# A change to a kernel

A Trainium2 kernel in raw Bass. Each change is traced through the code before it is run; then its result is given, and at the end why.

## The inputs

From the reference program:

~~~python
D_MODEL = 1024
BATCH = 1
SEQ = 512
DEPTH = 2
GRID_W = 64
CTX_LEN = 256
N_MOD = 9
D_FF = 2752
EPS = 1e-6
ATTN_HEADS = 4
Q_LORA = 256
KV_LORA = 128
NOPE_DIM = 128
ROPE_DIM = 64
AXIS_FREQS = ROPE_DIM // 4
V_DIM = 128
ATTN_WIDTH = ATTN_HEADS * V_DIM
ROPE_BASE = 10000.0
SM_SCALE = (NOPE_DIM + ROPE_DIM) ** -0.5
Q_BLOCK = 128
MLSTM_HEADS = 4
MLSTM_DH = 128
MLSTM_WIDTH = MLSTM_HEADS * MLSTM_DH
MLSTM_CHUNK = 64
CONV_K = 3
N_GATES = 4 * MLSTM_HEADS
IN_SIZES = (Q_LORA, KV_LORA, ROPE_DIM, 2 * MLSTM_WIDTH, MLSTM_WIDTH, MLSTM_WIDTH, N_GATES)
D_IN = Q_LORA + KV_LORA + ROPE_DIM + 4 * MLSTM_WIDTH + N_GATES
MIX_WIDTH = ATTN_WIDTH + MLSTM_WIDTH
kernel_name = 'hybrid_mla_mlstm_dit_block'
_drawn_inputs = setup_inputs
def setup_inputs(seed: int = 0) -> dict:
    key = jax.random.key(seed)
    ks = jax.random.split(key, 26)
    f32 = jnp.float32
    L, D = DEPTH, D_MODEL
    def nrm(k, shape, fan):
        return jax.random.normal(k, shape, f32) * (fan ** -0.5)
    def gain(k, shape):
        return 1.0 + 0.05 * jax.random.normal(k, shape, f32)
    i_bias = 0.1 * jax.random.normal(ks[20], (L, 2, MLSTM_HEADS), f32)
    f_bias = jnp.linspace(3.0, 6.0, MLSTM_HEADS, dtype=f32) + 0.1 * jax.random.normal(ks[21], (L, 2, MLSTM_HEADS), f32)
    return {
        'x': jax.random.normal(ks[0], (BATCH, SEQ, D), f32),
        'c': jax.random.normal(ks[1], (BATCH, D), f32),
        'ctx': jax.random.normal(ks[2], (BATCH, CTX_LEN, D), f32),
        'c_ctx': jax.random.normal(ks[3], (D,), f32),
        'w_mod': 0.5 * nrm(ks[4], (L, D, N_MOD * D), D),
        'b_mod': 0.02 * jax.random.normal(ks[5], (L, N_MOD * D), f32),
        'norm_pre': gain(ks[6], (L, 3, D)),
        'norm_post': gain(ks[7], (L, 3, D)),
        'ffn_w_gate': nrm(ks[8], (L, 2, D, D_FF), D),
        'ffn_w_up': nrm(ks[9], (L, 2, D, D_FF), D),
        'ffn_w_down': nrm(ks[10], (L, 2, D_FF, D), D_FF),
        'w_in': nrm(ks[11], (L, D, D_IN), D),
        'q_norm': gain(ks[12], (L, Q_LORA)),
        'w_uq': nrm(ks[13], (L, Q_LORA, ATTN_HEADS * (NOPE_DIM + ROPE_DIM)), Q_LORA),
        'kv_norm': gain(ks[14], (L, KV_LORA)),
        'w_ukv': nrm(ks[15], (L, KV_LORA, ATTN_HEADS * (NOPE_DIM + V_DIM)), KV_LORA),
        'attn_out_norm': gain(ks[16], (L, ATTN_WIDTH)),
        'conv_w': nrm(ks[17], (L, CONV_K, 2 * MLSTM_WIDTH), CONV_K),
        'conv_b': 0.02 * jax.random.normal(ks[18], (L, 2 * MLSTM_WIDTH), f32),
        'gate_b': jnp.stack([i_bias, f_bias], axis=2).reshape(L, 4, MLSTM_HEADS),
        'mlstm_norm': gain(ks[19], (L, MLSTM_WIDTH)),
        'w_out': nrm(ks[22], (L, MIX_WIDTH, D), MIX_WIDTH),
    }
def setup_inputs(seed=0):
    import zlib
    import numpy as np
    out = dict(_drawn_inputs(seed))
    spreads = {}
    factors = {'q_norm': 8.0,
     'kv_norm': 3.548,
     'attn_out_norm': 3.681,
     'conv_b': 8.0,
     'mlstm_norm': 3.385}
    for name, (base, spread) in spreads.items():
        noise = np.random.default_rng([zlib.crc32(name.encode()), seed]).standard_normal(out[name].shape)
        drawn = base * np.exp(spread * noise) if base else spread * noise
        out[name] = __import__('jax').numpy.asarray(drawn.astype(out[name].dtype))
    for name, factor in factors.items():
        out[name] = (out[name] * factor).astype(out[name].dtype)
    return out
~~~

## The kernel

This version passes the check below. Parts that the changes do not touch are left out, as marked.

~~~python
from contextlib import ExitStack
import functools
import numpy as np
import concourse.bass as bass
from concourse import mybir
F32 = mybir.dt.float32
F32R = mybir.dt.float32r
ALU = mybir.AluOpType
ACT = mybir.ActivationFunctionType
AX = mybir.AxisListType
P = 128
D = 1024
KD = D // P
SEQ = 512
# ... lines 15 to 41 left out
GROUPS = [(0, 5), (4, 5), (9, 5), (14, 7)]
# ... lines 43 to 45 left out
def classical_groups(l, j): return {(0, 0): 2, (L - 1, 1): len(GROUPS)}.get((l, j), 1)
def has_sevens(l, j): return classical_groups(l, j) < len(GROUPS)
RAW, CONV, MODR, MODR0 = 4, 2, 2, 6
HW = 384
# ... lines 50 to 64 left out
C_N = C_SIN + T
# ... lines 66 to 106 left out
    return full_halves(l) if (sub, post) in ((0, 0), (0, 1), (1, 0)) else out_halves(l)
def segments(start, width):
    out = []
    if start < CTX:
        out.append((start, min(width, CTX - start), 1))
    if start + width > CTX:
        a = max(start, CTX)
        out.append((a, start + width - a, 0))
# ... lines 115 to 134 left out
def tile_units(t):
    for l in range(L):
        i = t - mix_tile0(l)
        if 0 <= i < MIX_TILES:
# ... lines 139 to 142 left out
            return {UKN_TILE: 2 * HEADS, UVA_TILE: NT, UQN_TILE: 2 * HEADS, UQR_TILE: 4}.get(i, 2)
# ... lines 144 to 168 left out
    before = strassen_tile(t - 2)
# ... lines 170 to 223 left out
        for sub in range(3):
# ... lines 225 to 228 left out
def split_from(t): return 0 if fore_no(t) is None else FORE
# ... lines 230 to 233 left out
        for sub in range(3):
# ... lines 235 to 285 left out
    return FIRST[eng] if (l, sub) == (0, 0) else LEAD[eng]
def after(l, sub):
    return (l, sub + 1) if sub < 2 else (l + 1, 0)
def has_next(cur):
    return cur[0] < L
def norm_orders():
    sq, mean = {}, {}
    def walk(steps, prev, cur):
        for kind, *at in steps:
            if kind == "mean":
                mean[(prev if at[0] else cur) + tuple(at)] = len(mean)
            if kind == "ysq":
                sq[prev + (1, 1, at[0])] = len(sq)
            if kind == "xsq":
                for kk in (at[1], at[1] + 1):
                    sq[cur + (0, at[0], kk)] = len(sq)
    walk(FIRST_STATS, None, (0, 0))
    for l in range(L):
        for sub in range(3):
            walk(lead_steps(l, sub, "ACT"), None if (l, sub) == (0, 0) else (l, sub - 1) if sub else (l - 1, 2),
                 (l, sub))
            for k in range(KD):
                sq[l, sub, 1, 0, k] = len(sq)
            walk(tail_steps(l, sub, "ACT"), (l, sub), after(l, sub))
    return sq, mean
# ... lines 311 to 318 stand in the diff
MOD0 = 4
MOD_FREE = 8
UP, DOWN = 0, 1
MOD_AT = {
    (0, 0): {(0, UP): [2, 2, 2, 2, 0, 0], (0, DOWN): [0, 2, 2, 2, 2, 2, 2, 2], (1, UP): [2, 4, 2, 2, 2, 4, 2, 4, 2, 2],
             (1, DOWN): [2, 2, 0, 2, 2, 2, 2, 2], (2, UP): [2, 2, 2, 2, 2], (2, DOWN): [2, 2, 2, 2, 2, 2, 2, 0],
             (3, UP): [2, 2, 2, 2, 2, 0, 0]},
    (0, 1): {(0, UP): [2, 2, 2, 2, 0, 0], (0, DOWN): [0, 0, 0, 2, 2, 2, 2, 0], (1, UP): [2, 2, 2, 2, 2],
             (1, DOWN): [2, 2, 2, 2, 2, 2, 2, 0], (2, UP): [2, 2, 2, 2, 2], (2, DOWN): [2, 2, 2, 2, 2, 2, 2, 0],
             (3, UP): [2, 2, 2, 2, 0, 0, 0]},
    (1, 1): {(0, UP): [2, 2, 2, 2, 0, 0], (1, UP): [2, 2, 2, 2, 0, 0, 0, 0, 0, 0]},
}
MOD_AT[1, 0] = MOD_AT[0, 1]
def streams_of(u): return 1 if u >= MOD_UNITS + 10 else 2
def mod_steps(m): return sum(2 * streams_of(MOD0 + i // 4) for i in range(m)) + MOD_FREE
def mod_pieces(l, j, g, phase, step):
    at = 0
    for f in range(2 * l + j + 1):
        plan = MOD_AT.get((f // 2, f % 2), {})
        for gg in range(len(GROUPS)):
            for ph in (UP, DOWN):
                for st, n in enumerate(plan.get((gg, ph), [])):
                    if (f, gg, ph, st) == (2 * l + j, g, phase, step):
                        return [(MOD0 + (at + i) // 8, (at + i) % 8) for i in range(n)]
# ... lines 343 to 380 left out
def hybrid_backbone_kernel(nc, x, c, ctx_in, c_ctx, w_mod, b_mod, norm_pre, norm_post, ffn_w_gate, ffn_w_up,
# ... lines 382 to 384 left out
    with stack:
# ... lines 386 to 413 left out
        pair2 = [scr[:, 6], scr[:, 5]]
# ... lines 415 to 424 left out
        with ExitStack() as s:
# ... lines 426 to 433 left out
            tA = sb("tA", [P, 2, KD // 2, HW], F32R, s)
# ... lines 435 to 441 left out
            tF = overlay("tF", [P, 3, KD // 2, HW])
            yF = sb("yF", [P, KD, T], F32, s)
# ... lines 444 to 497 left out
        tsum_done, thi_done, tlo_done = sem("tsum_done"), sem("thi_done"), sem("tlo_done")
# ... lines 499 to 506 left out
        whi_done, wlo_done, unit_done = sem("whi_done"), sem("wlo_done"), sem("unit_done")
        silu_done, amul_done, ahi_done, alo_done, yadd_done = (
            sem(n) for n in ("silu_done", "amul_done", "ahi_done", "alo_done", "yadd_done"))
# ... lines 510 to 512 left out
        sq_done, stat_mm, std_done, inv_done, rstd_done = (
            sem(n) for n in ("sq_done", "stat_mm", "std_done", "inv_done", "rstd_done"))
# ... lines 515 to 689 left out
                assert t == mix_tile0(l) + MIX_TILES
            sp.dma_start(cst[:], consts[:, 0:C_PERS]).then_inc(cst_in, 16)
            sp.dma_start(xstage[:, 0:NTC], ctx_in[0].rearrange("(t p) d -> p t d", p=P)).then_inc(x_in, 16)
            sp.dma_start(xstage[:, NTC:NT], x[0].rearrange("(t p) d -> p t d", p=P)).then_inc(x_in, 16)
            w = w_mod[0].rearrange("(k p) n -> p k n", p=P)
            for m in range(4 * MOD0):
                if m >= MODR0:
                    sp.wait_ge(mod0_used, m - MODR0 + 1)
                j = m % 4
                sp.dma_start(modw0[:, m % MODR0], w[:, 2 * j:2 * j + 2, m // 4 * 512:(m // 4 + 1) * 512]).then_inc(
                    mod0_in[m % MODR0], 16)
            for l in range(L):
                ffn(l, 0)
                mixer(l)
                ffn(l, 1)
            for n in range(2):
                sp.wait_ge(oev, 2 * (n + 1))
                sp.dma_start(out[0, n * P:(n + 1) * P, :], ostage[:, n]).then_inc(o_out[0], 16)
            for i in range(4):
                at = slice(i % 2 * 512, (i % 2 + 1) * 512)
                sp.wait_ge(fin_out, i + 1)
                sp.dma_start(out[0, (2 + i // 2) * P:(3 + i // 2) * P, at], xtok[:, i // 2, at]).then_inc(o_out[1], 16)
            sp.wait_ge(o_out[0], 16 * 2)
            sp.wait_ge(o_out[1], 16 * 4)
# ... lines 714 to 720 stand in the diff
                pool.wait_ge(sq_done, SQ_AT[l, sub, post, n, k] + 1)
                if k > 1:
                    pool.wait_ge(acc_done, ADD_AT[l, sub, post, n, k - 1] + 1)
                pool.tensor_tensor(acc[post][:, 0:w], acc[post][:, 0:w], sq2[i % NSQ][:, 0:w], ALU.add
                                   ).then_inc(acc_done, 1)
            def next_lo(t, width=KD * P):
                if t + CONV < ALL_TILES and split_by_pool(t + 2):
                    cs, slot = t % 2, (t + 2) % RAW
                    pool.wait_ge(whi_done, splits_before(t + 2) + 1)
                    pool.wait_ge(wlo_done, splits_before(t + 2) + RAW)
                    at = slice(split_from(t + 2), width)
                    pool.tensor_tensor(wsp[:, cs, 1, at], raw[:, slot, at],
                                       wsp[:, cs, 0, at].bitcast(F32), ALU.subtract).then_inc(wlo_done, 1)
            def first_rows_lo(t):
                pool.wait_ge(fore_hi, fore_no(t) + 1)
                pool.tensor_tensor(wsp[:, t % 2, 1, 0:FORE], raw[:, t % RAW, 0:FORE],
                                   wsp[:, t % 2, 0, 0:FORE].bitcast(F32), ALU.subtract).then_inc(fore_lo, 1)
            def sums_of_inputs(l, j):
                (a0, w), (a1, _) = halves_of(l, 2 * j, 0)
                base, h = 40 * (2 * l + j), KD // 2
                n = [0]
                def low(p, k):
                    return hn[:, p, k, a0:a0 + w].bitcast(F32)
                def late(p, k):
# ... lines 745 to 750 left out
                f1, f2, f4 = tF[:, 0], tF[:, 1], tF[:, 2]
                for k in range(h):
                    put(k, f1, late(0, k), low(0, k), ALU.subtract, 0)
                for k in range(h):
                    put(k, tS, late(1, k), low(1, k), ALU.subtract, 0)
                for k in range(h):
                    put(k, f1, f1[:, k, 0:w], tS[:, k, 0:w], ALU.add, 2)
                for k in range(h):
                    put(k, tS, late(0, h + k), late(0, k), ALU.subtract, 3)
                for k in range(h):
                    put(k, f2, late(1, h + k), late(1, k), ALU.subtract, 0)
# ... lines 762 to 771 left out
            def sums_of_weights(l, j, g):
# ... lines 773 to 775 left out
                for i in range(G):
# ... lines 777 to 779 left out
                    if i == 0:
                        pool.wait_ge(tlo_done, 4 * (2 * l + j + 1))
# ... lines 782 to 881 left out
            for l in range(L):
                for sub in range(3):
# ... lines 884 to 896 left out
                    elif has_sevens(l, sub // 2):
# ... lines 898 to 902 left out
                    steps(tail_steps(l, sub, "POOL"), (l, sub), after(l, sub))
        @block.scalar
        def _(act):
# ... lines 906 to 910 left out
            def w_hi(t, used, width=KD * P):
# ... lines 912 to 914 left out
                if used is not None:
# ... lines 916 to 924 left out
                tg, tu = t0 + 2 * i, t0 + 2 * i + 1
                z, W = operand_slot(G, m), KD // 2 * P
                gate, up = raw[:, tg % RAW], raw[:, tu % RAW]
                src = (gate[:, 0:W], wsum[:, 1], up[:, 0:W], wsum[:, 0], gate[:, W:2 * W], up[:, W:2 * W], wsum[:, 2])[q]
                act.wait_ge(raw_in[tg % RAW], 32 * (tg // RAW + 1))
                act.wait_ge(raw_in[tu % RAW], 32 * (tu // RAW + 1))
                if q in (1, 2, 3, 6):
                    act.wait_ge(wsum_done, seven_sums(t0) + 4 * i + {3: 1, 1: 2, 2: 3, 6: 4}[q])
                act.wait_ge(unit_done, operand_free(t0, G, m))
                act.activation(wsp[:, (t0 + z // 2) % 2, 0, z % 2 * W:(z % 2 + 1) * W], src, ACT.Copy).then_inc(whi_done, 1)
            def square(l, sub, post, n, k):
                a, w = halves_of(l, sub, post)[n]
                if post:
                    act.wait_ge(yadd_done, last_down0(l, sub) + KD * n + k + 1 + 2)
                elif (l, sub) == (0, 0):
                    act.wait_ge(xev, KD * (n + 1))
                else:
                    act.wait_ge(x_done, KD * (post_event(l, sub, n) - 2) + k + 1)
                if k == 0:
                    last = [MEAN_AT[m] for m in MEANS if m[2] == post and MEAN_AT[m] < MEAN_AT[l, sub, post, n]]
                    if last:
                        act.wait_ge(stat_mm, last[-1] + 1)
                    dst = acc[post]
                elif paired(l, sub, post, n, k):
# ... lines 949 to 954 stand in the diff
                        act.wait_ge(acc_done, i - NSQ + 1)
                    dst = sq2[i % NSQ]
                src = y_of(sub) if post else xT
                act.activation(dst[:, 0:w], src[:, k, a:a + w], ACT.Square).then_inc(sq_done, 1)
            def root(l, sub, post, n):
                nt = halves_of(l, sub, post)[n][1] // P
                e = MEAN_AT[l, sub, post, n]
                act.wait_ge(stat_mm, e + 1)
                sums = ps[:, 6 + e % 2, HW:HW + nt]
                act.activation(sums, sums, ACT.Sqrt, bias=epsc).then_inc(std_done, 1)
            def high(l, sub, n, k):
                a, w = halves_of(l, sub, 0)[n]
                act.wait_ge(xr_done, KD * pre_event(l, sub, n) + k + 1)
                for s, sw, v in segments(a, w):
                    ins = act.activation(hn[:, 0, k, s:s + sw], tmp2[k % 2][:, s - a:s - a + sw], ACT.Identity,
                                         bias=gcol[:, 1, k, v:v + 1])
                ins.then_inc(hhi_done, 1)
            def next_hi(t, width=KD * P):
                if t + CONV >= ALL_TILES:
                    return
                seven = strassen_tile(t + 2)
                if seven:
                    for m in range(2 * (t + 2 - seven[0]), 2 * (t + 2 - seven[0]) + 2):
                        operand_hi(*seven, m)
                    return
                w_hi(t + 2, tile_free(t + 2), width)
            def steps(which, prev, cur):
                for kind, *at in which:
# ... lines 983 to 1000 left out
                    if kind == "gain":
                        a, w = halves_of(*prev, 1)[1]
                        y = yF[:, at[0], a:a + w]
                        act.wait_ge(sq_done, SQ_AT[prev + (1, 1, at[0])] + 1)
                        act.activation(y, y, ACT.Copy, scale=gcol[:, 2, at[0], 0:1]).then_inc(yg_done, 1)
                    if kind == "out":
                        i = at[0]
                        act.wait_ge(otr, i + 1)
                        act.activation(ostage[:, i // 2, (i % 2) * 512:(i % 2 + 1) * 512], ps[:, i], ACT.Copy
                                       ).then_inc(oev, 1)
                    if kind == "xsq":
                        for kk in (at[1], at[1] + 1):
                            square(*cur, 0, at[0], kk)
                    if kind == "pre":
                        for kk in (at[1], at[1] + 1):
                            high(*cur, at[0], kk)
            def first_out(l, sub):
                a, w = halves_of(l, sub, 0)[0]
                src = ps[:, HEAD_BANKS[0][0], 0:w]
                if sub == 1:
                    act.wait_ge(yr_done, KD * (post_event(l, 0, 1) + 1))
                    act.wait_ge(x_done, KD * (post_event(l, 0, 1) + 1))
                    act.wait_ge(unit_done, feat_unit(l, 0, 0))
                    act.activation(krg[:, a:a + w], src, ACT.Copy).then_inc(feat_out, 1)
                    return
                act.wait_ge(unit_done, units_before(first_tile0(l, sub)) + 1)
                act.wait_ge(acc_done, last_add(l, sub, 0, 1) + 1)
                act.wait_ge(amul_done, ffn_pair0(l, sub // 2) + 1)
# ... lines 1029 to 1038 stand in the diff
            def ffn(l, j):
                t0, q0 = ffn_tile0(l, j), ffn_pair0(l, j)
                hv = halves_of(l, 2 * j, 1)
                if (l, j) == (0, 0):
                    act.wait_ge(xev, 2 * KD)
                else:
                    act.wait_ge(x_done, KD * (pre_event(l, 2 * j, 1) - 1))
                if has_sevens(l, j):
                    act.dma_start(spill[:, :, hv[0][0]:T], xT[:, :, hv[0][0]:T]).then_inc(x_spilled, 16)
                def gated(n, b):
                    t, q, w = t0 + HEAD * n + 2 * b, q0 + 2 * n + b, hv[n][1]
                    act.wait_ge(unit_done, units_before(t) + 1)
                    act.wait_ge(acc_done, last_add(l, 2 * j, 0, 1) + 1)
                    act.wait_ge(amul_done, q + 1)
                    act.activation(sg2[b][:, 0:w], ps[:, HEAD_BANKS[n][2 * b], 0:w], ACT.Silu
                                   ).then_inc(silu_done, 1)
                def active_hi(n, b):
                    a, w = hv[n]
                    act.wait_ge(amul_done, q0 + 2 * n + b + 3)
                    act.activation(aT[:, b, 0, a:a + w], af2[b][:, 0:w], ACT.Copy).then_inc(ahi_done, 1)
                if (l, j) == (0, 0):
                    gated(0, 0)
                gated(0, 1)
                active_hi(0, 0)
                next_hi(t0 + HEAD)
# ... lines 1064 to 1088 left out
                def input_hi(dst, src, w, n):
                    act.wait_ge(tsum_done, 40 * (2 * l + j) + n)
                    act.activation(dst, src[:, :, 0:w], ACT.Copy).then_inc(thi_done, 1)
                def seven(t0, G, i, g):
# ... lines 1093 to 1096 left out
                    def ahead(m):
                        if m < QUARTERS * G:
                            operand_hi(t0, G, m)
                        elif m % QUARTERS == 1:
                            next_hi(t0 + 2 * G - 2, down_width(t0 + 2 * G))
                        elif m % QUARTERS == 3:
# ... lines 1103 to 1117 left out
                    if i > 0:
                        late_hi(q - 2, i - 1)
                    ahead(m0 + 6)
                    ahead(m0 + 7)
                    ahead(m0 + 8)
                    ahead(m0 + 9)
                    act.wait_ge(comb_done, 7 * c + 5)
                    act.activation(sg2[0][:, 0:w], sg2[0][:, 0:w], ACT.Silu).then_inc(silu_done, 1)
                    ahead(m0 + 10)
                    if g == len(GROUPS) - 1 and i == OWN_SLOTS:
                        act.wait_ge(mod_sum, mods_after(l, j))
                    act.wait_ge(amul_done, q + 3)
                    act.activation(aT[:, i, 0, a0:a0 + w], af2[0][:, 0:w], ACT.Copy).then_inc(ahi_done, 1)
                    if i == G - 1:
                        late_gate(q, c)
                        late_hi(q, i)
                def token_rows(k):
                    for i in {4: (0, 1), 5: (2, 3)}.get(k, ()):
                        act.wait_ge(xt_tr, i + 1)
                        act.activation(xtok[:, i // 2, (i % 2) * 512:(i % 2 + 1) * 512], ps[:, 2 * (i % 2)], ACT.Copy
                                       ).then_inc(xt_out, 1)
                w = hv[0][1]
                last = len(GROUPS) - 1
                for g, (c0, G) in enumerate(GROUPS):
# ... lines 1142 to 1152 stand in the diff
                    else:
                        for i in range(G):
                            seven(t0, G, i, g)
                    if g == last:
                        if (l, j) == (L - 1, 1):
                            return token_rows
                        if not has_sevens(l, j):
                            return
                        act.wait_ge(unit_done, units_before(last_tile0(l, 2 * j)))
                        for n, (a, w) in enumerate(hv):
                            act.dma_start(xT[:, :, a:a + w], spill[:, :, a:a + w]).then_inc(x_back[n], 16)
                        return
                    t0 = down_tile0(l, j, g)
                    for s in range(KD):
                        next_hi(t0 + s, down_width(t0 + s + 2))
                        if g == 0 and s == 0 and has_sevens(l, j):
                            input_hi(tD[:, 1, 0, :, 0:w], tF[:, 2], w, 40)
                        if g == classical_groups(l, j) - 1 and s == 1:
                            act.wait_ge(unit_done, units_before(t0))
                            input_hi(hn[:, 0, 0:KD // 2, hv[1][0]:hv[1][0] + w], tS, w, 24)
            def mixer(l):
                t0 = mix_tile0(l)
                fb = 2 * N_FEAT * l
                def hi_after(i):
# ... lines 1177 to 1315 left out
                def std(h, z=None):
                    tts = o_tts(l) if z is None else triples(l)[z]
# ... lines 1318 to 1379 left out
                def late(k):
# ... lines 1381 to 1389 left out
                return late
# ... lines 1391 to 1418 left out
            for l in range(L):
                for sub in range(3):
                    steps(lead_steps(l, sub, "ACT"), (l, sub - 1) if sub else (l - 1, 2), (l, sub))
                    late = mixer(l) if sub == 1 else ffn(l, sub // 2)
                    last_pass(l, sub, late)
                    steps(tail_steps(l, sub, "ACT"), (l, sub), after(l, sub))
        @block.vector
        def _(dve):
# ... lines 1427 to 1431 left out
            def w_lo(t, width=KD * P):
                dve.wait_ge(whi_done, splits_before(t) + 1)
                if fore_no(t) is not None:
# ... lines 1435 to 1484 left out
            def columns(l, sub, i):
                m, b = modL[l], vecA[:, l]
                part = (1, 0, 2)[i]
                dve.wait_ge(mod_sum, l * MOD_UNITS + 6 * sub + 2 * (part + 1))
                if i < 2 and (l, sub) != (0, 0):
                    dve.wait_ge(hlo_done, KD * pre_event(l, sub, 0))
                if i == 2 and (l, sub) != (0, 0):
                    dve.wait_ge(x_done, KD * post_event(l, sub, 0))
                r = slice((3 * sub + part) * KD, (3 * sub + part + 1) * KD)
                nv = streams_of(MOD_UNITS * l + 2 * (3 * sub + part))
                sums, bias = m[:, r, 0:nv], b[:, r].unsqueeze(2).broadcast_to([P, KD, nv])
                if part == 0:
                    link(dve.tensor_tensor(gcol[:, 1, :, 0:nv], sums, bias, ALU.add))
                    return
                link(dve.tensor_tensor(colt[:, :, 0:nv], sums, bias, ALU.add))
                gain = b[:, (VA_PRE if part == 1 else VA_POST) + sub * KD:][:, 0:KD].unsqueeze(2).broadcast_to([P, KD, nv])
                link(dve.scalar_tensor_tensor(out=gcol[:, i, :, 0:nv], in0=colt[:, :, 0:nv],
                                              scalar=1.0 if part == 1 else 1.0 if sub == 1 else 0.5, in1=gain,
                                              op0=ALU.add if part == 1 else ALU.mult, op1=ALU.mult))
# ... lines 1504 to 1538 left out
            def post_norm(l, sub, n, k):
# ... lines 1540 to 1543 left out
                if k == 0:
                    if sub == 1:
                        dve.wait_ge(mx_back[n], 16 * (l + 1))
                    elif has_sevens(l, sub // 2):
                        dve.wait_ge(x_back[n], 16 * (2 * l + sub // 2 + 1))
                    dve.wait_ge(rstd_done, MEAN_AT[l, sub, 1, n] + 1)
                    dve.wait_ge(hlo_done, KD * (pre_event(l, sub, 1) + 1 + (n if has_next(after(l, sub)) else 0)))
# ... lines 1551 to 1564 left out
            def down_evac(unit, dt, hv, n, before):
# ... lines 1566 to 1569 left out
                if before is None:
# ... lines 1571 to 1574 left out
            def steps(which, prev, cur):
                for kind, *at in which:
# ... lines 1577 to 1582 left out
                    if kind == "pair":
                        w = halves_of(*cur, 0)[1][1]
                        dve.wait_ge(sq_done, SQ_AT[cur + (0, 1, KD - 1)] + 1)
                        dve.tensor_tensor(pair2[0][:, 0:w], pair2[0][:, 0:w], pair2[1][:, 0:w], ALU.add
                                          ).then_inc(pair_done, 1)
                    if kind == "mean":
                        inv_root(*(prev if at[0] else cur), *at)
                    if kind == "root":
                        inv_root(*cur, 0, *at)
                    if kind == "post":
                        post_norm(*prev, *at)
                    if kind == "pre":
                        pre(*cur, *at)
            def last_evac(l, sub, n, dt, bank):
                a, w = halves_of(l, sub, 1)[n]
                dst = y_of(sub)[:, dt, a:a + w]
                src = ps[:, bank, 0:w]
                dve.wait_ge(unit_done, units_before(last_tile0(l, sub)) + KD * n + dt + 1)
                if sub == 1:
                    dve.tensor_copy(dst, src).then_inc(yadd_done, 1)
                else:
                    dve.wait_ge(yadd_done, last_down0(l, sub) + 2)
                    dve.tensor_tensor(dst, src, dst, ALU.add).then_inc(yadd_done, 1)
            def last_pass(l, sub, late=None):
                t0 = last_tile0(l, sub)
# ... lines 1608 to 1613 stand in the diff
                t0, q0, d0 = ffn_tile0(l, j), ffn_pair0(l, j), ffn_down0(l, j)
                hv = halves_of(l, 2 * j, 1)
                def product(q, b, w, bank, up, lo=0):
                    dve.wait_ge(unit_done, up)
                    dve.wait_ge(silu_done, q + 3)
                    dve.wait_ge(alo_done, q + 1)
                    dve.tensor_tensor(af2[b][lo:P, 0:w], ps[lo:P, bank, 0:w], sg2[b][lo:P, 0:w], ALU.mult
                                      ).then_inc(amul_done, 1)
                def active_low(q, b, kc, a, w, lo=0):
                    dve.wait_ge(ahi_done, q + 1)
                    low = aT[0:HALF, kc, 0, a:a + w] if lo else aT[:, kc, 1, a:a + w]
                    dve.tensor_tensor(low, af2[b][lo:P, 0:w], aT[lo:P, kc, 0, a:a + w].bitcast(F32), ALU.subtract
                                      ).then_inc(alo_done, 1)
                def activated(q, b, kc, a, w, bank, up, lo=0):
                    product(q, b, w, bank, up, lo)
                    active_low(q, b, kc, a, w, lo)
                def head_product(n, b):
                    product(q0 + 2 * n + b, b, hv[n][1], HEAD_BANKS[n][2 * b + 1], units_before(t0 + HEAD * n + 2 * b) + 2)
                def head_low(n, b):
                    active_low(q0 + 2 * n + b, b, b, *hv[n])
                dve.wait_ge(hlo_done, KD * (pre_event(l, 2 * j, 1) + 1))
                head_product(0, 0)
                head_product(0, 1)
                head_low(0, 0)
# ... lines 1638 to 1647 left out
                def mods(g, phase, step):
                    for u, e in mod_pieces(l, j, g, phase, step):
                        mod_tiles(u, (e,))
                        if e == 7:
                            summed.append(u)
# ... lines 1653 to 1663 left out
                def input_lo(dst, hi, src, w, n):
                    dve.wait_ge(thi_done, 4 * (2 * l + j) + n)
                    dve.tensor_tensor(dst, src[:, :, 0:w], hi.bitcast(F32), ALU.subtract).then_inc(tlo_done, 1)
# ... lines 1667 to 1681 left out
                def seven(t0, G, i, g):
# ... lines 1683 to 1686 left out
                    def low(m):
                        if m < QUARTERS * G:
                            operand_lo(t0, G, m)
                        elif m % QUARTERS == 1:
                            ahead(t0 + 2 * G - 2)
                        elif m % QUARTERS == 3:
# ... lines 1693 to 1714 left out
                    dve.wait_ge(comb_done, 7 * c + 2)
                    dve.tensor_tensor(af2[1][:, 0:w], ps[:, 3, 0:w], p167[:, 0:w], ALU.add).then_inc(comb_done, 1)
                    dve.tensor_tensor(p16[:, 0:w], ps[:, 3, 0:w], p16[:, 0:w], ALU.add).then_inc(comb_done, 1)
                    low(m0 + 7)
                    reduce_last()
                    mods(g, UP, i)
                    low(m0 + 8)
                    dve.wait_ge(unit_done, u0 + 5)
                    dve.tensor_tensor(sg2[0][:, 0:w], ps[:, 4, 0:w], p1[:, 0:w], ALU.add).then_inc(comb_done, 1)
                    dve.wait_ge(unit_done, u0 + 6)
                    dve.tensor_tensor(af2[0][:, 0:w], ps[:, 5, 0:w], p167[:, 0:w], ALU.add).then_inc(comb_done, 1)
                    low(m0 + 9)
                    dve.wait_ge(silu_done, q + 3)
                    dve.wait_ge(comb_done, 7 * c + 6)
                    dve.tensor_tensor(af2[0][:, 0:w], af2[0][:, 0:w], sg2[0][:, 0:w], ALU.mult).then_inc(amul_done, 1)
                    low(m0 + 10)
                    dve.wait_ge(unit_done, u0 + 7)
                    dve.tensor_tensor(sg2[1][:, 0:w], ps[:, 2, 0:w], p16[:, 0:w], ALU.add).then_inc(comb_done, 1)
                    active_lo(q, i, 0, a0)
                    if i == G - 1:
                        late_product(q)
                        active_lo(q, i, 1, a1)
                w, late = hv[0][1], slice(hv[1][0], hv[1][0] + hv[1][1])
                for g, (c0, G) in enumerate(GROUPS):
# ... lines 1739 to 1746 stand in the diff
                        for i in range(G):
                            seven(t0, G, i, g)
                    if g == len(GROUPS) - 1:
                        reduce_last()
                        return
                    t0 = down_tile0(l, j, g)
                    for s in range(KD):
                        d = d0 + 2 * s
                        unit = units_before(t0 + s) + 1
                        down_evac(unit, s, hv, 0, None if g == 0 else d - DOWN_OUT + 3)
                        reduce_last()
# ... lines 1758 to 1763 stand in the diff
                            input_lo(hn[:, 1, 0:KD // 2, late], hn[:, 0, 0:KD // 2, late], tS, w, 4)
                    d0 += DOWN_OUT
            def mixer(l):
                t0 = mix_tile0(l)
                fb = 2 * N_FEAT * l
                fh, oh = full_halves(l), out_halves(l)
                def lo_after(i):
                    next_lo(t0 + i)
                for i in range(HEAD, 2 * HEAD):
                    lo_after(i)
                dve.wait_ge(tab_in, 16 * (l + 1))
                for n, (a, w) in enumerate(fh):
                    dve.wait_ge(sel_done, 8 * l + 4 + n + 1)
                    dve.tensor_tensor(krT[:, a:a + w], ps[:, 6 + n, 0:w], cosT[:, 0, a:a + w], ALU.mult
                                      ).then_inc(kro_out, 1)
                for n, (a, w) in enumerate(fh):
                    dve.wait_ge(sel_done, 8 * l + 6 + n + 1)
                    link(dve.tensor_tensor(krt[:, n, 0:w], ps[:, 6 + n, 0:w], cosT[:, 1, a:a + w], ALU.mult))
                    dve.tensor_tensor(krT[:, a:a + w], krT[:, a:a + w], krt[:, n, 0:w], ALU.add
                                      ).then_inc(kro_out, 1)
                dve.wait_ge(gates_out, 4 * (l + 1))
                dve.scalar_tensor_tensor(out=rT, in0=rX, scalar=-1.0, in1=rX, op0=ALU.mult, op1=ALU.min
                                         ).then_inc(nabs_done, 1)
                for i, (src, dst, r2, gain, halves) in enumerate((
# ... lines 1788 to 2005 left out
                def late(k):
# ... lines 2007 to 2013 left out
                return late
# ... lines 2015 to 2043 left out
            dve.wait_ge(alo_done, 2)
            dve.memset(kc[:, 3:4], 0.0).then_inc(mod_step, MOD_FREE)
            def rows_evac(i):
                dve.wait_ge(vtr, i + 1)
                dve.tensor_copy((vecA if i % 2 else vecB)[:, i // 2], ps[:, 4 + i % 2, 0:VA_N if i % 2 else VB_N]
                                ).then_inc(vev, 1)
            def mod0_place(u):
                dve.wait_ge(mod_tr, u + 1)
                dve.tensor_copy(modT[:, 4 * u:4 * u + 4],
                                ps[:, 2 + u % 2, 0:P].rearrange("p (a b) -> p a b", b=32)[:, :, 0:2]
                                ).then_inc(mod_sum, 1)
            rows_evac(0)
            for i in range(2 * KD):
                dve.wait_ge(xtr, i + 1)
                n, k = i // KD, i % KD
                dve.tensor_copy(xT[:, k, n * HW:(n + 1) * HW], ps[:, 2 + i % 4, 0:HW]).then_inc(xev, 1)
            inv_root(0, 0, 0, 0)
            mod0_place(0)
            for i in range(1, 2 * L):
                rows_evac(i)
            for u in range(1, MOD0):
                mod0_place(u)
            columns(0, 0, 0)
            columns(0, 0, 1)
            for l in range(L):
# ... lines 2069 to 2078 stand in the diff
            dve.wait_ge(inv_done, e + 1)
            dve.wait_ge(xt_out, 4)
            dve.wait_ge(yg_tr, KD)
            for i in range(4):
                row = xtok[:, i // 2, (i % 2) * 512:(i % 2 + 1) * 512]
                dve.scalar_tensor_tensor(out=row, in0=ps[:, i], scalar=inv[:, e % 2, i // 2:i // 2 + 1], in1=row,
                                         op0=ALU.mult, op1=ALU.add).then_inc(fin_out, 1)
        @block.tensor
        def _(pe):
            def three(dst, w, x, first, last):
                pe.matmul(dst, w(0), x(0), start=first, stop=False)
                pe.matmul(dst, w(0), x(1), start=False, stop=False)
                return pe.matmul(dst, w(1), x(0), start=False, stop=last)
            def weight(cs, at, width=P):
                return lambda p: wsp[:, cs, p, at:at + width]
            def mean(l, sub, post, n):
                nt = halves_of(l, sub, post)[n][1] // P
                e = MEAN_AT[l, sub, post, n]
                if e >= 2:
                    rstd_used(*MEANS[e - 2])
                pe.wait_ge(acc_done, last_add(l, sub, post, n) + 1)
# ... lines 2100 to 2105 stand in the diff
                        ins = pe.matmul(ps[:, 6 + e % 2, HW + t:HW + t + 1], s[:, t * P:(t + 1) * P], ones[:, 0:1],
                                        start=m == 0, stop=m == len(sums) - 1)
                ins.then_inc(stat_mm, 1)
            def rstd_used(l, sub, post, n):
                if post:
                    pe.wait_ge(yr_done, KD * (post_event(l, sub, n) + 1))
                else:
                    pe.wait_ge(xr_done, KD * (pre_event(l, sub, n) + 1))
            def spread(l, sub, post, n):
                nt = halves_of(l, sub, post)[n][1] // P
                e = MEAN_AT[l, sub, post, n]
                pe.wait_ge(inv_done, e + 1)
                for t in range(nt):
                    ins = pe.matmul(ps[:, 6 + e % 2, t * P:(t + 1) * P], inv[:, e % 2, t:t + 1].broadcast_to([P, P]),
                                    ident, start=True, stop=True)
                ins.then_inc(rstd_done, 1)
            def mod_first(u):
                if u >= 2:
                    pe.wait_ge(mod0_out, u - 1)
                for j in range(4):
                    m = 4 * u + j
                    pe.wait_ge(mod0_in[m % MODR0], 16 * (m // MODR0 + 1))
                    for kk in range(2):
                        for b in range(4):
# ... lines 2130 to 2151 left out
            def output(bank, cs, G, a, w, x, ready=None, half=False, halfway=None):
                for k in range(G):
                    if ready is not None:
# ... lines 2155 to 2162 left out
                    if halfway is not None and k == KD // 2 - 1:
                        ins.then_inc(halfway, 1)
                ins.then_inc(unit_done, 1)
                if ready is not None:
# ... lines 2167 to 2173 left out
            def last_pass(l, sub, late=None):
                if sub == 1:
                    for dt in range(KD):
# ... lines 2177 to 2180 left out
                        late(dt)
# ... lines 2182 to 2184 left out
                for dt in range(KD):
                    if dt < 2 and has_sevens(l, sub // 2):
# ... lines 2187 to 2191 left out
            def active(q, G, n):
                def ready(k):
                    late = {0: 4, G - 2: 2, G - 1: 1} if n == 0 else {G - 1: 0}
                    if k in late:
                        pe.wait_ge(alo_done, q + 2 - late[k])
# ... lines 2197 to 2209 left out
            def head(l, sub, n, k, ready):
                t = first_tile0(l, sub) + HEAD * n + k
                a, w = halves_of(l, sub, 0)[n]
                if fore_no(t) is None:
                    pe.wait_ge(wlo_done, splits_before(t) + 1 + RAW)
                else:
                    assert ready is None
                    ready = lambda k: rows_split(t, k)
                output(HEAD_BANKS[n][k], t % 2, KD, a, w, normal, ready,
                       halfway=fore_used if fore_no(t + 2) is not None else None)
            def rows_split(t, k):
                if k == 0 and fore_no(t) is not None:
                    pe.wait_ge(fore_lo, fore_no(t) + 1)
                if k == (0 if fore_no(t) is None else KD // 2):
# ... lines 2224 to 2227 left out
            def head_pair(l, sub, n, ready, free):
                t = first_tile0(l, sub) + HEAD * n
                a, w = halves_of(l, sub, 0)[n]
                for k in range(0, KD, 2):
                    for i in range(2):
                        if (k, i) == (0, 1) and free is not None:
# ... lines 2234 to 2240 left out
                        if k == KD // 2 - 2 and fore_no(t + i + 2) is not None:
# ... lines 2242 to 2246 left out
            def small_steps(hooks, i, prev, cur, ready=None):
                def hook(k):
                    if ready is not None and k < KD:
# ... lines 2250 to 2259 left out
            def tail(hooks, prev, cur):
                for k in range(KD):
                    last_output(*prev, 1, k, k, small_steps(hooks, k, prev, cur))
                    if not has_next(cur):
                        for i in {4: (0, 1), 5: (2, 3)}.get(k, ()):
                            rows_out(i)
                        for kk in {6: range(KD - 2), 7: (KD - 2, KD - 1)}.get(k, ()):
                            scaled_turn(kk)
                if not has_next(cur):
# ... lines 2269 to 2284 left out
            def token_rows(dt):
                a, w = halves_of(L - 1, 2, 1)[1]
                for i in {3: (0, 1), 4: (2, 3)}.get(dt, ()):
# ... lines 2288 to 2295 left out
            def ffn(l, j):
# ... lines 2297 to 2332 left out
                def seven(t0, G, i, g):
# ... lines 2334 to 2337 left out
                    if i == 0:
                        pe.wait_ge(amul_done, q + 2)
                        pe.wait_ge(tlo_done, 4 * (2 * l + j + 1))
# ... lines 2341 to 2351 left out
                    product(t0, G, m0 + 3, 3, lambda p, k: tA[:, p, k, 0:w])
# ... lines 2353 to 2382 left out
            def mixer(l):
# ... lines 2384 to 2601 left out
                def mix_turns(n, ks, idle=0):
                    a, w = oh[n]
                    for k in ks:
# ... lines 2605 to 2607 left out
                        elif k < HEADS + 2:
# ... lines 2609 to 2694 left out
            for l in range(L):
                for sub in range(3):
                    lead(lead_steps(l, sub, "PE"), (l, sub - 1) if sub else (l - 1, 2), (l, sub))
                    late = mixer(l) if sub == 1 else ffn(l, sub // 2)
                    last_pass(l, sub, late)
                    tail(tail_steps(l, sub, "PE"), (l, sub), after(l, sub))
# ... lines 2701 to 2703 left out
def kernel(**inputs):
# ... lines 2705 to 2708 left out
    for name in _INS:
        a = np.ascontiguousarray(inputs[name])
        arrays[f"in_{name}"] = a
        args.append(nc.dram_tensor(f"in_{name}", a.shape, mybir.dt.from_np(a.dtype), kind="ExternalInput").ap())
    arrays["in_consts"] = constants()
    args.append(nc.dram_tensor("in_consts", (P, C_N), F32, kind="ExternalInput").ap())
    args.append(nc.dram_tensor("out", (1, SEQ, D), F32, kind="ExternalOutput").ap())
# ... lines 2716 to 2718 left out
~~~

## The check

Each version is built for the chip and then run in the instruction-level simulator with its race detector on. The run must end, and the outputs must be finite and agree with the reference within bounds. A version can fail by a data race, a semaphore race, a deadlock, NaN or inf, wrong values, a read of memory that it has not written, or a refusal by the build. The simulator fills memory that was never written with NaN and refuses most reads of bytes that still belong to an earlier tile. The race detector takes semaphore waits and drains, with what follows from them, as order. Queue order serves between TensorE's matmuls and transposes, except in the row-tile case below; on another engine it does not order a compute instruction's write after an earlier compute instruction's read, whatever the distance. It also counts as data races, when nothing orders them, two engines on one PSUM bank and 32-partition quadrant, reads included; two matmuls from different row tiles of one tiling mode into one bank and quadrant; and two Pool instructions in which different Q7 cores both read or both write the same 16 partitions, the cores being counted from each operand's start partition. A wait on an engine's compute instruction covers its earlier compute instructions. Most reads of SBUF or PSUM bytes last written under another tensor's name are refused, padding included.

## Change 1, to the kernel above

~~~diff
--- before.py
+++ after.py
@@ -311,8 +311,11 @@
 SQ_AT, MEAN_AT = norm_orders()
 MEANS = sorted(MEAN_AT, key=MEAN_AT.get)
 def paired(l, sub, post, n, k): return (l, sub) != (0, 0) and not post and n == 1 and k >= KD - 2
-ADD_AT = {at: i for i, at in enumerate(at for at in sorted(SQ_AT, key=SQ_AT.get) if at[-1] > 0 and not paired(*at))}
-def last_add(l, sub, post, n): return ADD_AT[l, sub, post, n, KD - 1 - 2 * paired(l, sub, post, n, KD - 1)]
+def single(l, sub, post, n, k): return (l, sub) != (0, 0) and not post and n == 0 and k == KD - 1
+ADD_AT = {at: i for i, at in enumerate(at for at in sorted(SQ_AT, key=SQ_AT.get) if at[-1] > 0 and not paired(*at) and not single(*at))}
+def last_add(l, sub, post, n):
+    at = (l, sub, post, n)
+    return ADD_AT[at + (KD - 1 - 2 * paired(*at, KD - 1) - single(*at, KD - 1),)]
 def pairs_at(l, sub): return 3 * l + sub
 NSQ = 4
 MOD_UNITS = 2 * NMOD
@@ -714,7 +717,7 @@
         @block.gpsimd
         def _(pool):
             def add(l, sub, post, n, k):
-                if k == 0:
+                if k == 0 or single(l, sub, post, n, k):
                     return
                 i = ADD_AT[l, sub, post, n, k]
                 w = halves_of(l, sub, post)[n][1]
@@ -949,6 +952,8 @@
                     if k == KD - 1:
                         act.wait_ge(stat_mm, MEAN_AT[(l, sub - 1, 1, 1) if sub else (l - 1, 2, 1, 1)] + 1)
                     dst = pair2[k - KD + 2]
+                elif single(l, sub, post, n, k):
+                    dst = pair2[0]
                 else:
                     i = ADD_AT[l, sub, post, n, k]
                     if i >= NSQ:
@@ -1029,10 +1034,10 @@
                 act.activation(sg2[0][:, 0:w], src, ACT.Silu).then_inc(silu_done, 1)
             def last_pass(l, sub, late=None):
                 for k in range(KD):
-                    if late is not None and k < 2:
+                    if k < 2:
                         next_hi(last_tile0(l, sub) + k, last_width(l, sub))
                     square(l, sub, 1, 0, k)
-                    if late is None or k >= 2:
+                    if k >= 2:
                         next_hi(last_tile0(l, sub) + k, last_width(l, sub))
                     if late is not None:
                         late(k)
@@ -1142,11 +1147,10 @@
                     t0 = up_tile0(l, j, g)
                     if g < classical_groups(l, j):
                         for i in range(3 if g == 0 else G):
-                            if g == 0 and i == 2 and has_sevens(l, j):
-                                input_hi(tA[:, 0, :, 0:w], tF[:, 0], w, 12)
                             chunk(t0 + 2 * i, pairs_before(l, j, g) + 2 * i + (4 if g == 0 else 0),
                                   2 + i if g == 0 else i, g == 0 and i == 2)
                         if g == 0 and has_sevens(l, j):
+                            input_hi(tA[:, 0, :, 0:w], tF[:, 0], w, 12)
                             act.wait_ge(x_spilled, 16 * (2 * l + j + 1))
                             act.wait_ge(xr_done, KD * (pre_event(l, 2 * j, 1) + 1))
                             input_hi(tD[:, 0, 0, :, 0:w], tF[:, 1], w, 32)
@@ -1608,6 +1612,11 @@
                 for dt in range(KD):
                     last_evac(l, sub, 0, dt, 4 + dt % 2)
                     next_lo(t0 + dt, last_width(l, sub))
+                    if dt == 1:
+                        columns(l, sub, 2)
+                        if has_next(after(l, sub)):
+                            columns(*after(l, sub), 0)
+                            columns(*after(l, sub), 1)
                     if late is not None:
                         late(dt)
             def ffn(l, j):
@@ -1739,8 +1748,6 @@
                     t0 = up_tile0(l, j, g)
                     if g < classical_groups(l, j):
                         for i in range(3 if g == 0 else G):
-                            if g == 0 and i == 2 and has_sevens(l, j):
-                                input_lo(tA[:, 1, :, 0:w], tA[:, 0, :, 0:w], tF[:, 0], w, 1)
                             chunk(t0 + 2 * i, pairs_before(l, j, g) + 2 * i + (4 if g == 0 else 0),
                                   2 + i if g == 0 else i, g, i, g == 0 and i == 2)
                     else:
@@ -1758,6 +1765,8 @@
                         mods(g, DOWN, s)
                         down_evac(unit + 1, s, hv, 1, None if g == 0 else d - DOWN_OUT + 4)
                         ahead(t0 + s)
+                        if g == 0 and s == 0 and has_sevens(l, j):
+                            input_lo(tA[:, 1, :, 0:w], tA[:, 0, :, 0:w], tF[:, 0], w, 1)
                         if g == 0 and s < 2 and has_sevens(l, j):
                             input_lo(tD[:, s, 1, :, 0:w], tD[:, s, 0, :, 0:w], tF[:, 1 + s], w, 2 + s)
                         if g == classical_groups(l, j) - 1 and s == 2:
@@ -2069,10 +2078,6 @@
                 for sub in range(3):
                     steps(lead_steps(l, sub, "DVE"), (l, sub - 1) if sub else (l - 1, 2), (l, sub))
                     late = mixer(l) if sub == 1 else ffn(l, sub // 2)
-                    columns(l, sub, 2)
-                    if has_next(after(l, sub)):
-                        columns(*after(l, sub), 0)
-                        columns(*after(l, sub), 1)
                     last_pass(l, sub, late)
                     steps(tail_steps(l, sub, "DVE"), (l, sub), after(l, sub))
             e = MEAN_AT[L - 1, 2, 1, 1]
@@ -2100,6 +2105,9 @@
                 sums = [acc[post]]
                 if paired(l, sub, post, n, KD - 1):
                     pe.wait_ge(pair_done, pairs_at(l, sub))
+                    sums.append(pair2[0])
+                if single(l, sub, post, n, KD - 1):
+                    pe.wait_ge(sq_done, SQ_AT[l, sub, post, n, KD - 1] + 1)
                     sums.append(pair2[0])
                 for t in range(nt):
                     for m, s in enumerate(sums):
~~~

### Trace

1. Hunks in order.
 - `single` marks the pre-norm, half 0, k=7 square, except at (0,0). `ADD_AT` drops it and `last_add` steps back by one.
 - Pool `add` returns early for it.
 - ACT `square` writes it to `pair2[0]` = `scr[:, 6]`.
 - ACT `last_pass` puts `next_hi` before `square` for k<2 in every sub-block.
 - ACT `input_hi(tA…)` moves from before chunk i=2 to after the chunks (`thi_done`, reads `tF[:,0]`).
 - DVE `last_pass` gains `columns` at dt==1, and the three calls before it go.
 - DVE `input_lo(tA…)` moves from before chunk i=2 to down step s==0 (`tlo_done`).
 - PE `mean` waits on `sq_done` and appends `pair2[0]` to its operands.

2. Index arithmetic. For half 0 outside (0,0), squares k=1..6 have adds, and `last_add` = `ADD_AT[..., 7-0-1]` = k=6. For half 1, `paired` is true at 7, giving 7-2=5, as before. For post or (0,0), it is 7. No key is missing. In Pool, k=6 waits for the add of k=5, which exists. Slot `i % NSQ` is taken from the same `ADD_AT` on both ACT and Pool, and ACT's `acc_done >= i-NSQ+1` follows the renumbered adds. The counts agree.

3. Does the sum still contain eight terms? Half 0: k=0 goes to `acc[0]`, k=1..6 are added, and k=7 sits in `pair2[0]`. PE waits `acc_done >= last_add+1` and `sq_done >= SQ_AT[...,7]+1`, then loops over two sums with `start=m == 0` and stop on the second. Each column t is a complete start/stop pair before the next t, so no open group has its bits cleared before its second matmul. The same two-operand form serves the paired half, so shape and dtype are as already used.

4. Can ACT overwrite `pair2[0]` while PE still reads it for half 0? The next shown writer is the half 1, k=6 square, whose `paired` branch waits only for k=7. Its k=0 square comes earlier on ACT, and there `last[-1]` is the most recent pre mean, (l,sub,0,0). So `act.wait_ge(stat_mm, last[-1] + 1)` precedes the k=6 write and covers PE's reads. The DVE `pair` add waits for half 1's k=7 square, hence also follows.

5. Reverse direction: the half 0, k=7 write against the previous block's PE and DVE use of `pair2[0]`. At half 0, k=0, `last[-1]` is the previous block's pre mean of half 1. PE had waited `pair_done` before that mean, so both DVE and PE accesses are behind the wait. For (0,1) the previous block is (0,0), which never used `pair2`.

6. Other names on `scr[:, 6]`? The scratch layout (around `pair2`) is left out. At the new write, ACT has waited `x_done` for the previous post-norm half 0, k=7, which follows that block's half 0 evacuations on DVE. A scratch use by the half 1 post-norm would lie between the new write and the mean. The printed lines neither show nor exclude such an alias. `pair2[1]` carries an explicit wait for the post mean while `pair2[0]` carries none, which fits slot 6 having no post-phase sharer. This remains the main open point.

7. ACT `last_pass` reorder. At k=0, `next_hi(t0)` prepares t0+2, subject to `tile_free(t0+2)`; the square waits for `yadd_done` from `last_evac` of dt=0. Could PE need the square? dt=0 and dt=1 use banks 4 and 5, and dt=2 needs DVE's evacuation of bank 4, which waits `unit_done` and an earlier `yadd_done`, neither of them on the square. DVE `next_lo(t0)` waits `whi_done` for t0+2, which now comes sooner. At k=2 and k=7 the order is square then split, as before for the FFN. The mixer already had a non-None `late`, so it is unaltered. No cycle appears.

8. `tA` counts on `thi_done`, for base 4(2l+j). ACT order stays tA (1), tD slot 0 (2), tD slot 1 at s=0 (3), tS at the later step (4). DVE at s=0 runs `input_lo` with n=1 and then n=2; at s=1 n=3; then n=4. Every wait names the matching write. ACT's tA and first tD writes come before its down steps and need only `tsum_done`, `x_spilled` and `xr_done`, so DVE's wait at s=0 cannot be circular on the shown lines.

9. Who reads tA, and when? PE `seven` waits `tlo_done >= 4*(2l+j+1)`, all four low writes, before products with `tA`. Its relative order among the four is immaterial. For `tF[:,0]`, Pool writes f1 in puts 1-4 and rewrites it in 9-12; `tsum_done` 12 covers both. Pool's `sums_of_weights` also waits for all four `tlo_done` before its first sums, which protects a shared region from the later read. Puts near the end of `sums_of_inputs` are left out, as is the base of `overlay("tF")`. The neighbouring planes 1 and 2 were already read in down steps 0 and 1, so only plane 0's lifetime is lengthened, now past chunk 2 and the s=0 evacuations. The new y writes go to `yF`, a separate `sb` allocation, made after the overlay.

10. `columns` relocation. Removed calls carried waits on `mod_sum`, `hlo_done` and `x_done`; all travel inside the function. At FFN end `reduce_last()` has run before the return, so `mod_sum` needs nothing issued later. `gcol[:,0:2]` is overwritten only after `hlo_done` covers all previous pre-norm halves, and `gcol[:,2]` only after `x_done` covers earlier post-norms. These also close the DVE write-after-read question, which queue order would not.

11. Are the new columns ready for ACT? `high` waits `xr_done`, from DVE work in later steps. `gain` reads `gcol[:,2]` after ACT's half 1 squares, each of which waited `yadd_done` from half 1 evacuations issued by DVE after dt==1. That wait covers the earlier column writes. In the final block `has_next` is false, so only part 2 is computed. DVE dt=1 stalls at most on already satisfied counts, so banks 4 and 5 still drain.

12. Weighing. No certain fault follows from the printed lines. The riskiest new access is the `single` square into `pair2[0]`, closed against its known readers by the k==0 wait on `stat_mm`. Residual risks are a data race through an unseen alias of `scr[:, 6]`, or plane 0 of `tF` read after its bytes are reused. The forecast is a pass, with a data race as the likeliest alternative.

Verdict before the run: it passes the check (chance of passing: 73 in 100).

### Result

The version failed with a data race.

~~~text
RaceCondition: Single-core race (core 0)
WRITE(yF) without proper synchronization with prior op READ(tF) which is Activation instruction #109, but this WRITE is only synchronized with Activation instructions through #108.
Prior Instruction I-3493 : ACT Activation wait:S[tsum_done]>=12 out=[dt.float32r@tA_set:[[3072, 128], [1, 1536]]] in=[dt.float32@tF_set:[[4608, 128], [1, 1536]], 0, 1, 0] func=ActivationFunctionType.Copy  update:S[thi_done]++1
Current Instruction I-8868 : DVE TensorCopy wait:S[unit_done]>=19 out=[dt.float32@yF_set:[[6144, 128], [1, 384]]] in=[dt.float32@ps_set+2048:[[4096, 128], [1, 384]]]  update:S[yadd_done]++1
~~~

## Trying a fix

The message pairs ACT's `input_hi(tA…)`, I-3493, reading `tF` after `tsum_done>=12`, with DVE's `yF` copy I-8868, which waits only for `unit_done>=19` and is ordered behind ACT through #108. So `yF` shares bytes with `tF`; with a common base, which is likely, dt 0 and 1 of `yF` cover plane 0. The move put the ACT read behind the chunks, and DVE's `input_lo(tA…)`, whose `thi_done` wait orders it, behind both evacuations of s=0. That `input_lo` also subtracts from `tF[:, 0]`, so it would meet bytes already written as `yF`. A repair has to put both reads before the first evacuation. Waiting for `thi_done` alone would leave DVE's own late read, so `input_lo` moves ahead, followed by a `tlo_done` wait, since queue order does not cover DVE's write after its read.

~~~diff
--- before.py
+++ after.py
@@ -1761,4 +1761,7 @@
                         d = d0 + 2 * s
                         unit = units_before(t0 + s) + 1
+                        if g == 0 and s == 0 and has_sevens(l, j):
+                            input_lo(tA[:, 1, :, 0:w], tA[:, 0, :, 0:w], tF[:, 0], w, 1)
+                            dve.wait_ge(tlo_done, 4 * (2 * l + j) + 1)
                         down_evac(unit, s, hv, 0, None if g == 0 else d - DOWN_OUT + 3)
                         reduce_last()
@@ -1766,6 +1769,4 @@
                         down_evac(unit + 1, s, hv, 1, None if g == 0 else d - DOWN_OUT + 4)
                         ahead(t0 + s)
-                        if g == 0 and s == 0 and has_sevens(l, j):
-                            input_lo(tA[:, 1, :, 0:w], tA[:, 0, :, 0:w], tF[:, 0], w, 1)
                         if g == 0 and s < 2 and has_sevens(l, j):
                             input_lo(tD[:, s, 1, :, 0:w], tD[:, s, 0, :, 0:w], tF[:, 1 + s], w, 2 + s)
~~~

The `thi_done` wait in `input_lo` now orders ACT's read before every `yF` write, and the `tlo_done` wait orders DVE's own read. Counts keep their order 1 to 4. ACT reaches its conversion after chunk 2, with no shown need of a down evacuation, so a deadlock is unlikely. The conversions stay behind the chunks. The main risk is a second fault hidden so far, such as an unseen user of `scr[:, 6]` beside the new square. Chance of passing: 77 in 100.

The patched version passed the check.

The run bears out the sharing of bytes and the order of conversion and evacuation, but the common base of `yF` and `tF` stays a likely reading. The patched version was not run on a chip. The patch cures the fault. It gives up the low part's place behind the s=0 evacuations, and the first of them now waits for it. The old place before chunk 2 would take back that move. No run tested the `tlo_done` wait alone.

## Why change 1 failed

The rule that decides the case is that memory shared by two tensors may be rewritten by a compute instruction only when a semaphore wait or a drain, or what follows from them, orders the write after each earlier reader. By the check's rule, that includes a reader on the writer's own engine, unless the engine is TensorE.

Before the change, both conversions of plane 0 stood ahead of chunk 2. DVE had then already waited for ACT's conversion when it reached the down steps. Its own read was likely covered through the semaphore waits of that chunk and of `down_evac`.

A chip would be harmed. The engines synchronize only through semaphores, as the Trainium skill's architecture page states, and the misplaced low part is wrong in plain program order: with a common base, the first two of the four k-slices of `tA[:, 1]` would hold y values minus the high part (not run).

The trace in hindsight. Step 9 failed. It called `yF` "a separate `sb` allocation, made after the overlay" and treated the longer life of plane 0 as harmless. Disjoint bytes were assumed.

The printed pair suggests otherwise. `tF = overlay("tF", [P, 3, KD // 2, HW])` is not passed the stack `s`, and `yF = sb("yF", [P, KD, T], F32, s)` follows at once. The old schedule fits the sharing. Plane 1 is read by s=0 and plane 2 by s=1, ahead of `yF` blocks 2 and 4, while plane 0 was read before chunk 2, ahead of block 0. Laying 1536 floats per plane against 768 per `dt` would have exposed the move.

Step 8 checked that the `thi_done` counts match and that the waits are not circular. It never asked what `down_evac(unit, s, hv, 0, ...)` writes before `input_lo` in the same trip.

Step 12 kept reuse of plane 0's bytes as a residual risk but did not follow it to either the race or the overwritten read. It ranked the `single` square into `pair2[0]` as the riskiest new access, and step 6 called an alias of `scr[:, 6]` the main open point. The patched version keeps that square unchanged and passes.

To carry over. When a read of an overlaid buffer moves later, lay its bytes against the tensors that share them, and find the wait or drain that orders each reader before the first write of those bytes, a reader on the writer's own engine included unless that engine is TensorE.
